# A change to a kernel

A Trainium2 kernel in Tile for eight cores. Each change is traced through the code before it is run; then its result is given, and at the end why.

## The inputs

From the reference program:

~~~python
D_MODEL = 1024
BATCH = 1
SEQ = 512
DEPTH = 2
N_MIXERS = 2
EXPAND = 2
D_INNER = EXPAND * D_MODEL
M_HEADS = 4
M_HEAD_DIM = D_INNER // M_HEADS
CONV_WIDTH = 4
G_HEADS = 4
G_KEY_DIM = D_INNER // 2
G_KEY_HEAD = G_KEY_DIM // G_HEADS
G_VAL_HEAD = D_INNER // G_HEADS
G_GATE_RANK = 16
G_GATE_TAU = 16.0
G_IN_WIDTH = 2 * G_KEY_DIM + 2 * D_INNER + G_GATE_RANK
CHUNK = 64
NORM_EPS = 1e-6
N_MLSTM_LAYERS = (DEPTH + 1) // 2
N_GLA_LAYERS = DEPTH // 2
kernel_name = 'hybrid_mlstm_gla_sandwich'
_drawn_inputs = setup_float32
def setup_float32(seed: int = 0) -> dict:
    key = jax.random.key(0)
    ks = jax.random.split(key, 24)
    nA, nB, E, D = N_MLSTM_LAYERS, N_GLA_LAYERS, D_INNER, D_MODEL
    def nrm(k, shape, scale=1.0):
        return jax.random.normal(k, shape, jnp.float32) * scale
    f_bias = jnp.linspace(3.0, 6.0, M_HEADS, dtype=jnp.float32)[None, :] + nrm(ks[10], (nA, M_HEADS), 0.1)
    i_bias = nrm(ks[11], (nA, M_HEADS), 0.1)
    return {
        'x': nrm(ks[0], (BATCH, SEQ, D)),
        'pre_norm_w': 1.0 + nrm(ks[1], (DEPTH, D), 0.02),
        'post_norm_w': 1.0 + nrm(ks[2], (DEPTH, D), 0.02),
        'm_w_in': nrm(ks[3], (nA, D, 2 * E), D ** -0.5),
        'm_conv_w': nrm(ks[4], (nA, CONV_WIDTH, E), CONV_WIDTH ** -0.5),
        'm_conv_b': nrm(ks[5], (nA, E), 0.02),
        'm_wq': nrm(ks[6], (nA, M_HEADS, M_HEAD_DIM, M_HEAD_DIM), M_HEAD_DIM ** -0.5),
        'm_wk': nrm(ks[7], (nA, M_HEADS, M_HEAD_DIM, M_HEAD_DIM), M_HEAD_DIM ** -0.5),
        'm_wv': nrm(ks[8], (nA, M_HEADS, M_HEAD_DIM, M_HEAD_DIM), M_HEAD_DIM ** -0.5),
        'm_w_gate': nrm(ks[9], (nA, 3 * E, 2 * M_HEADS), 0.1 * (3 * E) ** -0.5),
        'm_b_gate': jnp.concatenate([i_bias, f_bias], axis=-1),
        'm_norm_w': 1.0 + nrm(ks[12], (nA, E), 0.02),
        'm_skip': 1.0 + nrm(ks[13], (nA, E), 0.02),
        'm_w_out': nrm(ks[14], (nA, E, D), E ** -0.5),
        'g_w_in': nrm(ks[15], (nB, D, G_IN_WIDTH), D ** -0.5),
        'g_w_gate_up': nrm(ks[16], (nB, G_GATE_RANK, G_KEY_DIM), G_GATE_RANK ** -0.5),
        'g_b_gate': nrm(ks[17], (nB, G_KEY_DIM), 0.1),
        'g_norm_w': 1.0 + nrm(ks[18], (nB, E), 0.02),
        'g_w_out': nrm(ks[19], (nB, E, D), E ** -0.5),
    }
def setup_float32(seed=0):
    import zlib
    import numpy as np
    out = dict(_drawn_inputs(seed))
    spreads = {}
    factors = {}
    for name, (base, spread) in spreads.items():
        noise = np.random.default_rng([zlib.crc32(name.encode()), seed]).standard_normal(out[name].shape)
        drawn = base * np.exp(spread * noise) if base else spread * noise
        out[name] = __import__('jax').numpy.asarray(drawn.astype(out[name].dtype))
    for name, factor in factors.items():
        out[name] = (out[name] * factor).astype(out[name].dtype)
    return out
def setup_inputs():
    return {k: jnp.asarray(v).astype(jnp.bfloat16) for k, v in setup_float32(0).items()}
~~~

## The kernel

This version passes the check below.

~~~python
import math
import concourse.bass as bass
from concourse import mybir
from concourse.replica_groups import get_cc_xor_peer_info
ACT = mybir.ActivationFunctionType
ALU = mybir.AluOpType
AX = mybir.AxisListType
ET = mybir.EngineType
BF = mybir.dt.bfloat16
F32 = mybir.dt.float32
HEAD = ("core_a", "core_b")
ALL = ("core_a", "core_b", "hbm")
GROUPS = [list(range(8))]
EPS = 1e-6
T16 = 1.0 / 16
LNEXP = "natural_log_exp_and_others"
def input_shard_spec():
    return {
        "m_conv_w": (None, None, ALL),
        "m_conv_b": (None, ALL),
        "m_wq": (None, HEAD, None, None),
        "m_wk": (None, HEAD, None, None),
        "m_wv": (None, HEAD, None, None),
        "m_norm_w": (None, ALL),
        "m_skip": (None, ALL),
        "g_w_gate_up": (None, None, ALL),
        "g_b_gate": (None, ALL),
        "g_norm_w": (None, ALL),
    }
def kernel(tc, ins, outs):
    nc = tc.nc
    out = outs[0]
    ds = bass.ds
    with (
        tc.sbuf_pool(name="sb", bufs=1) as sb,
        tc.sbuf_pool(name="wk", bufs=2) as wk,
        tc.psum_pool(name="pa", bufs=6) as pa,
        tc.psum_pool(name="pm", bufs=1) as pm,
        tc.psum_pool(name="pw", bufs=1) as pwp,
        tc.manual_schedule(engines={ET.PE, ET.Activation, ET.DVE, ET.SP}),
    ):
        body(nc, tc, ins, out, ds, sb, wk, pa, pm, pwp)
def body(nc, tc, ins, out, ds, sb, wk, pa, pm, pwp):
    V, S, P, G = nc.vector, nc.scalar, nc.tensor, nc.gpsimd
    def big(shape=(128, 512), dt=F32):
        return pa.tile(list(shape), dt, name="a", tag="a")
    def after(inst, *earlier):
        for e in earlier:
            tc.add_manual_dep(inst.ins, e.ins.name, mybir.DependencyInfo(mybir.DependencyClass.Sync, mybir.DependencyReason.DATA), reason="dma order")
        return inst
    def kp(ap):
        return ap.rearrange("(k p) e -> p k e", p=128)
    def to_peer(cc, *sends):
        for arm in tc.SwitchCoreId([ET.Pool], n=128):
            pi = get_cc_xor_peer_info(arm.logical, 1)
            for dst, src, sem in sends:
                cc.remote_dma(dst, src, remote_sem=sem, pid=pi.peer_pid, routing_id=pi.peer_routing_id, dma_engine_mask=pi.peer_dma_mask)
        for dst, _, sem in sends:
            cc.wait_inc(sem, bin(pi.peer_dma_mask).count("1"), acquire=[dst])
    zz = sb.tile([128, 512], BF, name="zz")
    V.memset(zz[:], 0.0)
    idf = sb.tile([128, 128], F32, name="idf")
    G.memset(idf[:], 0.0)
    G.affine_select(out=idf[:], in_=idf[:], pattern=[[-1, 128]], compare_op=ALU.not_equal, fill=1.0, base=0, channel_multiplier=1)
    idb = sb.tile([128, 128], BF, name="idb")
    V.tensor_copy(out=idb[:], in_=idf[:])
    epst = sb.tile([128, 1], F32, name="epst")
    V.memset(epst[:], EPS)
    onf = sb.tile([128, 128], F32, name="onf")
    V.memset(onf[:], 1.0)
    onb = sb.tile([128, 128], BF, name="onb")
    V.memset(onb[:], 1.0)
    pk = sb.tile([128, 4, 516], BF, name="pk")
    pk2 = sb.tile([128, 4, 516], BF, name="pk2")
    V.memset(pk[:, :, 0:4], 0.0)
    xt = sb.tile([128, 4, 1024], BF, name="xt", tag="T_xt")
    v0 = sb.tile([8, 128], BF, name="v0")
    def load_x(n):
        return nc.sync.dma_start(out=xt[:, n, :], in_=ins["x"][0, n * 128:(n + 1) * 128, :])
    load_x(0)
    nc.sync.dma_start(out=v0[:], in_=ins["pre_norm_w"][0].rearrange("(r c) -> r c", c=128))
    lastx = load_x(1)
    v1 = sb.tile([5, 256], BF, name="v1")
    nc.sync.dma_start(out=v1[0:4, :], in_=ins["m_conv_w"][0])
    nc.sync.dma_start(out=v1[4:5, :], in_=ins["m_conv_b"][:, :])
    gpid = nc.gpsimd.partition_id()
    pid = nc.sync.partition_id()
    def offs(p):
        r = p % 2
        return p * 256, (p // 2) * 512 + (256 - r * 256), r * 256, 256 - r * 256
    own, _, lo, lx = offs(pid)
    gown, goth, glo, _ = offs(gpid)
    wu = sb.tile([128, 8, 256], BF, name="wu", tag="T_wu")
    win = kp(ins["m_w_in"][0])
    for h in range(2):
        nc.sync.dma_start(out=wu[:, 4 * h:4 * h + 4, :], in_=win[:, 4 * h:4 * h + 4, ds(own, 256)])
        load_x(2 + h)
    wg = sb.tile([128, 3, 4, 8], BF, name="wg")
    gw = ins["m_w_gate"][0].rearrange("(i h) g -> i h g", i=3)
    for o, c in ((gown, 0), (goth, 2)):
        for i in range(3):
            after(G.dma_start(out=wg[:, i, c:c + 2, :], in_=gw[i, ds(o, 256), :].rearrange("(k p) g -> p k g", p=128)), lastx)
    bgr = sb.tile([128, 8], BF, name="bgr")
    G.dma_start(out=bgr[:], in_=ins["m_b_gate"][0].partition_broadcast(128))
    v2 = sb.tile([16, 128], BF, name="v2")
    r = 0
    for src, rows in (
        (ins["m_norm_w"][0], 2), (ins["m_skip"][0], 2), (ins["g_norm_w"][0], 2), (ins["pre_norm_w"][1], 8),
    ):
        G.dma_start(out=v2[r:r + rows, :], in_=src.rearrange("(r c) -> r c", c=128))
        r += rows
    wq = sb.tile([128, 4, 256], BF, name="wq", tag="T_wq")
    wkk = sb.tile([128, 4, 256], BF, name="wkk", tag="T_wkk")
    wv = sb.tile([128, 4, 256], BF, name="wv")
    wqo = sb.tile([128, 2, 256], BF, name="wqo", tag="T_wqo")
    wko = sb.tile([128, 2, 256], BF, name="wko", tag="T_wko")
    wvo = sb.tile([128, 2, 256], BF, name="wvo", tag="T_wvo")
    for t, o, nm in ((wq, wqo, "m_wq"), (wkk, wko, "m_wk"), (wv, wvo, "m_wv")):
        a = kp(ins[nm][0, 0, ds(lo, 256), :])
        nc.sync.dma_start(out=t[:, 0:2, :], in_=a[:, :, ds(lo, 256)])
        nc.sync.dma_start(out=o[:], in_=a[:, :, ds(lx, 256)])
    wz = sb.tile([128, 8, 256], BF, name="wz", tag="T_wz")
    for t, nm in ((wq, "m_wq"), (wkk, "m_wk"), (wv, "m_wv")):
        nc.sync.dma_start(out=t[:, 2:4, :], in_=kp(ins[nm][0, 0, ds(lx, 256), :])[:, :, ds(lo, 256)])
    nc.sync.dma_start(out=wz[:], in_=win[:, :, ds(own + 2048, 256)])
    wo = sb.tile([128, 16, 1024], BF, name="wo")
    wod, wo_n = [], [0]
    def load_wo(n):
        for _ in range(n):
            c = wo_n[0]
            wo_n[0] += 1
            wod.append(after(
                nc.sync.dma_start(out=wo[:, c:c + 1, :], in_=kp(ins["m_w_out"][0, 128 * c:128 * (c + 1), :])),
                *wod[-2:-1]))
    xo = sb.tile([128, 512], BF, name="xo")
    pw = sb.tile([128, 2, 512], BF, name="pw")
    for h in range(2):
        nc.sync.dma_start(out=pw[h * 64:(h + 1) * 64, :, :], in_=ins["post_norm_w"][:, h * 512:(h + 1) * 512].partition_broadcast(64))
        nc.sync.dma_start(out=xo[h * 64:(h + 1) * 64, :], in_=ins["x"][0, ds(pid * 64, 64), h * 512:(h + 1) * 512])
    load_wo(4)
    o512 = sb.tile([128, 128], BF, name="o512")
    G.memset(o512[:], 1.0 / 512)
    tri = sb.tile([128, 128], F32, name="tri")
    G.affine_select(out=tri[:], in_=onf[:], pattern=[[1, 128]], compare_op=ALU.is_ge, fill=0.0, base=0, channel_multiplier=-1)
    zr = sb.tile([128, 512], F32, name="zr", tag="T_zr")
    G.memset(zr[:], 0.0)
    mbig = sb.tile([128, 128], F32, name="mbig")
    G.tensor_scalar(out=mbig[:], in0=tri[:], scalar1=-1e30, scalar2=1e30, op0=ALU.mult, op1=ALU.add)
    bg = sb.tile([128, 4, 2, 2], F32, name="bg")
    for u in range(2):
        G.tensor_scalar(out=bg[:, :, u, :], in0=bgr[:].rearrange("p (g h) -> p h g", g=2), scalar1=0.125, scalar2=None, op0=ALU.mult)
    comb = sb.tile([128, 128], F32, name="comb")
    G.memset(comb[:], 0.0)
    for b in (0, 64, -64):
        G.affine_select(out=comb[:], in_=comb[:], pattern=[[-1, 128]], compare_op=ALU.not_equal, fill=1.0 / 1024, base=b, channel_multiplier=1)
    trm = sb.tile([128, 128], F32, name="trm")
    G.tensor_scalar(out=trm[:], in0=tri[:], scalar1=-1.0, scalar2=None, op0=ALU.add)
    tri16 = sb.tile([128, 128], F32, name="tri16")
    G.tensor_scalar(out=tri16[:], in0=tri[:], scalar1=T16, scalar2=None, op0=ALU.mult)
    mcum = sb.tile([128, 128], BF, name="mcum")
    G.tensor_copy(out=mcum[:], in_=tri[:])
    mend = sb.tile([128, 128], BF, name="mend")
    G.tensor_scalar(out=mend[:], in0=tri[:], scalar1=-1.0, scalar2=1.0, op0=ALU.mult, op1=ALU.add)
    mmid = sb.tile([128, 128], BF, name="mmid")
    m64 = sb.tile([128, 128], BF, name="m64")
    for h in range(2):
        c = slice(64 * h, 64 * h + 64)
        G.tensor_tensor(out=mmid[:, c], in0=tri[:, c], in1=tri[:, 64 * h + 31:64 * h + 32].to_broadcast([128, 64]), op=ALU.subtract)
    t63 = tri[:, 63:64].to_broadcast([128, 64])
    G.tensor_tensor(out=m64[:, 0:64], in0=t63, in1=tri[:, 0:64], op=ALU.subtract)
    G.tensor_tensor(out=m64[:, 64:128], in0=tri[:, 64:128], in1=t63, op=ALU.subtract)
    o16 = sb.tile([128, 1], F32, name="o16")
    G.memset(o16[:], 0.0)
    G.affine_select(out=o16[:], in_=o16[:], pattern=[[-1, 1]], compare_op=ALU.not_equal, fill=1.0, base=-16, channel_multiplier=1)
    gr = sb.tile([128, 8, 32], BF, name="gr")
    G.memset(gr[:], 0.0)
    gup = sb.tile([128, 128], BF, name="gup")
    G.memset(gup[:], 0.0)
    apart = sb.tile([128, 1280], BF, name="apart")
    G.memset(apart[64:128, 0:512], 0.0)
    def warm(n, rhs=None):
        p = pwp.tile([128, 512], F32, name="w", tag="w")
        for _ in range(n):
            P.matmul(p[:], lhsT=zz[:, 0:128], rhs=zz[:] if rhs is None else rhs, start=True, stop=True)
    def rms_scale(ssq_ap, name, scale, n=1):
        l = wk.tile([128, n], F32, name="l" + name, tag="rl")
        S.activation(l[:], ssq_ap, ACT.Ln, bias=epst[:], scale=scale)
        e = wk.tile([128, n], F32, name="e" + name, tag="re")
        S.activation(e[:], l[:], ACT.Exp, scale=-0.5)
        return e
    S.preload_act_table_set(LNEXP)
    pre0 = sb.tile([128, 8], F32, name="pre0")
    cv = sb.tile([128, 2, 5], F32, name="cv")
    dg = sb.tile([128, 8, 128], BF, name="dg")
    ss = sb.tile([128, 4], F32, name="ss")
    hT = sb.tile([128, 8, 512], BF, name="hT", tag="T_hT")
    sqa = sb.tile([128, 1024], BF, name="sqa")
    sqb = sb.tile([128, 1024], BF, name="sqb")
    px = [[big((128, 4, 256), BF) for _ in range(2)] for _ in range(2)]
    pu = [big(), big()]
    def square(n):
        if n % 2 == 0:
            V.tensor_tensor_reduce(out=sqa[:], in0=xt[:, n, :], in1=xt[:, n, :], scale=1.0, scalar=0.0, op0=ALU.mult, op1=ALU.add, accum_out=ss[:, n:n + 1])
        else:
            S.activation(sqb[:], xt[:, n, :], ACT.Square, accum_out=ss[:, n:n + 1])
    def x_trans(n):
        for k in range(8):
            P.transpose(px[n // 2][k // 4][:, k % 4, (n % 2) * 128:(n % 2) * 128 + 128], xt[:, n, k * 128:(k + 1) * 128], idb[:])
    def x_evict(t, *ks):
        for k in ks:
            o, i_ = hT[:, k, 256 * t:256 * t + 256], px[t][k // 4][:, k % 4, :]
            if k < 4:
                V.tensor_scalar(out=o, in0=i_, scalar1=pre0[:, k:k + 1], scalar2=None, op0=ALU.mult)
            else:
                S.activation(o, i_, ACT.Copy, scale=pre0[:, k:k + 1])
    def u_own(t, *ks):
        for k in ks:
            for b in range(2):
                P.matmul(pu[b][:, 256 * t:256 * t + 256], lhsT=wu[:, k, b * 128:(b + 1) * 128], rhs=hT[:, k, 256 * t:256 * t + 256], start=(k == 0), stop=(k == 7))
    warm(6)
    square(0)
    x_trans(0)
    warm(1)
    pv0 = pm.tile([128, 8], BF, name="pv0", tag="m")
    P.transpose(pv0[:], v0[:], idb[0:8, 0:8])
    V.tensor_copy(out=pre0[:], in_=pv0[:])
    square(1)
    x_trans(1)
    x_evict(0, 0, 1, 2, 3, 4, 5, 6, 7)
    warm(1)
    pv1 = pm.tile([128, 2, 8], BF, name="pv1", tag="m")
    for b in range(2):
        P.transpose(pv1[:, b, 0:5], v1[:, b * 128:(b + 1) * 128], idb[0:5, 0:5])
    V.tensor_copy(out=cv[:], in_=pv1[:, :, 0:5])
    square(2)
    u_own(0, 0, 1, 2, 3)
    for b in range(2):
        for j in range(4):
            if b == 0:
                V.tensor_scalar(out=dg[:, j, :], in0=idb[:], scalar1=cv[:, b, j:j + 1], scalar2=None, op0=ALU.mult)
            else:
                S.activation(dg[:, 4 + j, :], idb[:], ACT.Copy, scale=cv[:, b, j:j + 1])
    x_trans(2)
    u_own(0, 4, 5, 6, 7)
    warm(1)
    square(3)
    x_trans(3)
    l = wk.tile([128, 4], F32, name="lx", tag="rl")
    S.activation(l[:], ss[:], ACT.Ln, bias=epst[:], scale=1.0 / 1024)
    rs = sb.tile([128, 4], BF, name="rs")
    S.activation(rs[:], l[:], ACT.Exp, scale=-0.5)
    x_evict(1, 0, 1, 2, 3, 4, 5, 6, 7)
    warm(1)
    idv = idf[:].unsqueeze(1).to_broadcast([128, 4, 128])
    dr = sb.tile([128, 4, 128], BF, name="dr")
    V.tensor_tensor(out=dr[:], in0=idb[:].unsqueeze(1).to_broadcast([128, 4, 128]), in1=rs[:].unsqueeze(2).to_broadcast([128, 4, 128]), op=ALU.mult)
    u_own(1, 0, 1, 2, 3, 4)
    prb = big()
    P.matmul(prb[:], lhsT=onb[:], rhs=dr[:].rearrange("p a b -> p (a b)"), start=True, stop=True)
    u_own(1, 5, 6, 7)
    rb = sb.tile([128, 512], F32, name="rb", tag="T_rb")
    S.activation(rb[:], prb[:], ACT.Copy)
    S.preload_act_table_set("silu_and_others")
    def proj(w, col, n_k, rhs):
        p = big()
        for k in range(n_k):
            P.matmul(p[:], lhsT=w[:, k, col:col + 128], rhs=rhs(k), start=(k == 0), stop=(k == n_k - 1))
        return p
    def hk0(k):
        return hT[:, k, :]
    def wtrans(nm, w, o):
        p = big((128, 4, 256), BF)
        for e in range(4):
            for d in range(2):
                P.transpose(p[:, e, d * 128:(d + 1) * 128], w[:, d, e * 128:(e + 1) * 128] if e < 2 else o[:, d, (e - 2) * 128:(e - 1) * 128], idb[:])
        return sb.tile([128, 4, 256], BF, name="wT" + nm, tag="T_wT" + nm), p
    wT = [wtrans("q", wq, wqo), wtrans("k", wkk, wko), wtrans("v", wv, wvo)]
    for b in range(2):
        V.tensor_tensor(out=pk[:, b, 4:516], in0=pu[b][:], in1=rb[:], op=ALU.mult)
    for t, p in wT:
        V.tensor_copy(out=t[:], in_=p[:])
    for b in range(2):
        pc = big()
        for j in range(4):
            P.matmul(pc[:], lhsT=dg[:, b * 4 + j, :], rhs=pk[:, b, 1 + j:513 + j], start=(j == 0), stop=(j == 3))
        S.activation(pk[:, 2 + b, 4:516], pc[:], ACT.Silu, bias=cv[:, b, 4:5])
    S.preload_act_table_set(LNEXP)
    qk = sb.tile([128, 4, 512], BF, name="qk", tag="T_qk")
    qk2 = sb.tile([128, 4, 512], BF, name="qk2", tag="T_qk2")
    glr = sb.tile([128, 8, 8], F32, name="glr")
    rec = sb.tile([128, 3, 8, 64], BF, name="rec", tag="T_rec")
    bcr = sb.tile([128, 2, 2, 8, 64], BF, name="bcr", tag="T_bcr")
    cm = tc.collective(replica_groups=GROUPS, shared_outs=[pk2[:], glr[:], qk2[:], rec[:], bcr[:]], sems=7)
    cc = cm.__enter__()
    sm = cc.sems
    to_peer(cc, *[(pk2[:, 2 * h:2 * h + 2], pk[:, 2 * h:2 * h + 2], sm[h]) for h in range(2)])
    def uT(d, a, n):
        return (pk if d < 2 else pk2)[:, d % 2, 4 + a:4 + a + n]
    def uck(d):
        return (pk if d < 2 else pk2)[:, 2 + d % 2, 4:516]
    pqk = [big() for _ in range(4)]
    def qk_mm(i, *d_s):
        w = wq if i < 2 else wkk
        for d in d_s:
            P.matmul(pqk[i][:], lhsT=w[:, d, (i % 2) * 128:(i % 2) * 128 + 128], rhs=uck(d), start=(d == 0), stop=(d == 3))
    pg = pm.tile([128, 2, 2, 8], F32, name="pg", tag="m")
    for d in range(2):
        for i in range(2):
            for e in range(4):
                P.matmul(pg[:, 0, d, :], lhsT=wT[i][0][:, e, d * 128:(d + 1) * 128], rhs=wg[:, i, e, :], start=(i + e == 0), stop=(i == 1 and e == 3))
        for e in range(4):
            P.matmul(pg[:, 1, d, :], lhsT=wT[2][0][:, e, d * 128:(d + 1) * 128], rhs=wg[:, 2, e, :], start=(e == 0), stop=(e == 3))
    wgd = sb.tile([128, 4, 4, 2, 2], BF, name="wgd")
    for u in range(2):
        V.tensor_copy(out=wgd[:, :, :, u, :], in_=pg[:].rearrange("p a d (g h) -> p (a d) h g", g=2))
    for i in range(4):
        qk_mm(i, 0)
    pgt = pm.tile([128, 4, 16], F32, name="pgt", tag="m")
    for t in range(4):
        for i in range(4):
            s = (0, 1, 2, 3)[i]
            P.matmul(pgt[:, t, :], lhsT=pk[:, s, 4 + t * 128:4 + (t + 1) * 128], rhs=wgd[:, (s + 2) % 4].rearrange("p a b c -> p (a b c)"), start=(i == 0), stop=(i == 3))
    gl = sb.tile([128, 8, 4, 2], F32, name="gl")
    V.tensor_tensor(
        out=gl[:], in0=pgt[:].rearrange("p t (s g) -> p s t g", g=2),
        in1=bg[:].rearrange("p h u g -> p (h u) g").unsqueeze(2).to_broadcast([128, 8, 4, 2]), op=ALU.add)
    inc = cc.remote_dma_broadcast_einops(glr[:], gl[:].rearrange("p s t g -> p (s t g)"), remote_sem=sm[2], rearrange="R p (S f) -> S p R f", sizes={"f": 8})
    cc.wait_inc(sm[2], inc, acquire=[glr[:]])
    for i in range(4):
        qk_mm(i, 1)
    pv2 = pm.tile([128, 16], BF, name="pv2", tag="m")
    P.transpose(pv2[:, 0:14], v2[0:14, :], idb[0:14, 0:14])
    vec = sb.tile([128, 14], F32, name="vec")
    V.tensor_copy(out=vec[:], in_=pv2[:, 0:14])
    mns, gnw, pre1 = sb.tile([128, 4], F32, name="mns"), vec[:, 4:6], vec[:, 6:14]
    V.tensor_scalar(out=mns[:], in0=vec[:, 0:4], scalar1=0.5, scalar2=None, op0=ALU.mult)
    ucs = sb.tile([128, 2, 512], BF, name="ucs", tag="T_ucs")
    for b in range(2):
        G.tensor_scalar(out=ucs[:, b, :], in0=pk[:, 2 + b, 4:516], scalar1=mns[:, 2 + b:3 + b], scalar2=None, op0=ALU.mult)
    gs = sb.tile([128, 4, 2], F32, name="gs")
    for i in (0, 2, 1, 3):
        qk_mm(i, 2, 3)
        if i < 2:
            S.activation(qk[:, i, :], pqk[i][:], ACT.Copy)
        else:
            V.tensor_copy(out=qk[:, i, :], in_=pqk[i][:])
        if i == 2:
            V.tensor_reduce(out=gs[:].rearrange("p a b -> p (a b)"), in_=glr[:].rearrange("p r f -> p f r"), axis=AX.X, op=ALU.add)
            ga = sb.tile([128, 4], F32, name="ga")
            V.scalar_tensor_tensor(out=ga[:], in0=gs[:, :, 1], scalar=-1.0, in1=gs[:, :, 1], op0=ALU.mult, op1=ALU.max)
    S.activation(ga[:], ga[:], ACT.Exp, scale=-1.0)
    S.activation(ga[:], ga[:], ACT.Ln, bias=1.0)
    lf = sb.tile([128, 4], F32, name="lf")
    V.scalar_tensor_tensor(out=lf[:], in0=gs[:, :, 1], scalar=0.0, in1=ga[:], op0=ALU.min, op1=ALU.subtract)
    to_peer(cc, (qk2[:], qk[:], sm[3]))
    wod.append(cc.last_trigger)
    load_wo(12)
    S.preload_act_table_set("exp_and_others")
    vs = sb.tile([128, 4, 256], BF, name="vs", tag="T_vs")
    pvs = [big((128, 2, 256)) for _ in range(2)]
    def v_blk0(*bs):
        for s in bs:
            for d in range(4):
                P.matmul(pvs[s // 2][:, s % 2, :], lhsT=uT(d, s * 128, 128), rhs=wv[:, d, :], start=(d == 0), stop=(d == 3))
    v_blk0(0, 1)
    S.activation(vs[:, 0:2, :], pvs[0][:], ACT.Copy)
    lfs = sb.tile([128, 4], F32, name="lfs")
    V.tensor_tensor_scan(out=lfs[:], data0=lf[:], data1=zr[:, 0:4], initial=0.0, op0=ALU.add, op1=ALU.add)
    pF = pm.tile([128, 4], F32, name="pF", tag="m")
    P.matmul(pF[:], lhsT=trm[:], rhs=lf[:], start=True, stop=False)
    P.matmul(pF[:], lhsT=onf[:], rhs=lfs[:], start=False, stop=True)
    fs = sb.tile([128, 4], F32, name="fs")
    aa = sb.tile([128, 4], F32, name="aa")
    V.tensor_sub(out=aa[:], in0=gs[:, :, 0], in1=pF[:])
    V.tensor_copy(out=fs[:], in_=pF[:])
    df = sb.tile([128, 4, 128], F32, name="df", tag="T_df")
    G.tensor_tensor(out=df[:], in0=idv, in1=fs[:].unsqueeze(2).to_broadcast([128, 4, 128]), op=ALU.mult)
    da = sb.tile([128, 4, 128], BF, name="da", tag="T_da")
    pA = big()
    ms = sb.tile([128, 4, 128], F32, name="ms", tag="T_ms")
    msf = ms[:].rearrange("p a b -> p (a b)")
    md = sb.tile([128, 4, 128], F32, name="md", tag="T_md")
    v_blk0(2)
    for h in range(2):
        b = slice(2 * h, 2 * h + 2)
        V.tensor_tensor(out=da[:, b], in0=idb[:].unsqueeze(1).to_broadcast([128, 2, 128]), in1=aa[:, b].unsqueeze(2).to_broadcast([128, 2, 128]), op=ALU.mult)
        P.matmul(pA[:, 256 * h:256 * h + 256], lhsT=onb[:], rhs=da[:, b].rearrange("p a b -> p (a b)"), start=True, stop=True)
    aw = sb.tile([128, 4], F32, name="aw")
    V.tensor_scalar(out=aw[:], in0=aa[:], scalar1=-0.5 * math.log(512.0), scalar2=None, op0=ALU.add)
    v_blk0(3)
    S.activation(vs[:, 2:4, :], pvs[1][:], ACT.Copy)
    V.tensor_tensor_scan(out=msf[:, 0:256], data0=pA[:, 0:256], data1=zr[:, 0:256], initial=0.0, op0=ALU.max, op1=ALU.max)
    V.tensor_tensor_scan(out=msf[:, 256:512], data0=pA[:, 256:512], data1=zr[:, 0:256], initial=msf[:, 255:256], op0=ALU.max, op1=ALU.max)
    for h in range(2):
        b = slice(2 * h, 2 * h + 2)
        V.tensor_tensor(out=md[:, b], in0=ms[:, b], in1=mbig[:].unsqueeze(1).to_broadcast([128, 2, 128]), op=ALU.add)
    ws = []
    for j in range(4):
        n = 512 - 128 * j
        w = sb.tile([128, n], F32, name=f"w{j}", tag=f"w{j}")
        if j < 3:
            S.activation(w[:, 128:n], msf[:, 128 * (j + 1):512], ACT.Exp, bias=aw[:, j:j + 1], scale=-1.0)
        S.activation(w[:, 0:128], md[:, j, :], ACT.Exp, bias=aw[:, j:j + 1], scale=-1.0)
        ws.append(w)
    pS = [big() for _ in range(4)]
    def s_mm(j, src, first):
        n = 512 - 128 * j
        for e in range(2):
            P.matmul(pS[j][:, 0:n], lhsT=src[:, 2 + e, j * 128:(j + 1) * 128], rhs=src[:, e, 128 * j:512], start=(first and e == 0), stop=(not first and e == 1))
    for j in range(4):
        s_mm(j, qk, True)
    sws = []
    for j in range(4):
        n = 512 - 128 * j
        s_mm(j, qk2, False)
        sw = sb.tile([128, n], BF, name=f"sw{j}", tag=f"sw{j}")
        V.tensor_tensor(out=sw[:], in0=pS[j][:, 0:n], in1=ws[j][:], op=ALU.mult)
        sws.append(sw)
    pFb = big()
    P.matmul(pFb[:], lhsT=onf[:], rhs=df[:].rearrange("p a b -> p (a b)"), start=True, stop=True)
    em = sb.tile([128, 512], F32, name="em", tag="T_em")
    V.tensor_tensor(out=em[:], in0=pFb[:], in1=msf, op=ALU.add)
    V.tensor_scalar(out=em[:], in0=em[:], scalar1=-40.0, scalar2=None, op0=ALU.max)
    S.activation(em[:], em[:], ACT.Exp, scale=-2.0)
    zt = [sb.tile([128, 512], F32, name=f"zt{b}", tag=f"T_wT{'qk'[b]}") for b in range(2)]
    sz = sb.tile([128, 2, 512], BF, name="sz", tag="T_sz")
    bc = sb.tile([128, 2, 2, 512], BF, name="bc", tag="T_bc")
    pz = [big()]
    def z_mm(b, *ks):
        for k in ks:
            P.matmul(pz[b][:], lhsT=wz[:, k, 128 * b:128 * b + 128], rhs=hT[:, k, :], start=(k == 0), stop=(k == 7))
    def z_act(b):
        V.tensor_tensor(out=zt[b][:], in0=pz[b][:], in1=rb[:], op=ALU.mult)
    def z_tanh(b):
        S.activation(sz[:, b, :], zt[b][:], ACT.Tanh, scale=0.5)
    def z_use(b):
        V.scalar_tensor_tensor(out=sz[:, b, :], in0=sz[:, b, :], scalar=1.0, in1=zt[b][:], op0=ALU.add, op1=ALU.mult)
        V.tensor_scalar(out=bc[:, b, 0, :], in0=sz[:, b, :], scalar1=mns[:, b:b + 1], scalar2=None, op0=ALU.mult)
        V.tensor_tensor(out=bc[:, b, 1, :], in0=ucs[:, b, :], in1=sz[:, b, :], op=ALU.mult)
        inc = cc.remote_dma_broadcast_einops(bcr[:, b], bc[:, b], remote_sem=sm[5 + b], rearrange="R p c (S t) -> S p c R t")
        cc.wait_inc(sm[5 + b], inc, acquire=[bcr[:, b]])
        return cc.last_trigger
    z_mm(0, 0, 1)
    pd, pn0, pn1 = big(), big(), big()
    for x, p in enumerate((pd, pn0, pn1)):
        for j in range(4):
            P.matmul(p[:, 128 * j:512], lhsT=onb[:] if x == 0 else vs[:, j, 128 * x - 128:128 * x], rhs=sws[j][:], start=(j == 0), stop=(j == 3))
    pay = sb.tile([128, 3, 512], BF, name="pay", tag="T_pay")
    d2 = sb.tile([128, 512], F32, name="d2", tag="T_da")
    S.activation(d2[:], pd[:], ACT.Square)
    V.tensor_tensor(out=pay[:, 2, :], in0=d2[:], in1=em[:], op=ALU.max)
    S.activation(pay[:, 0, :], pn0[:], ACT.Copy)
    V.tensor_copy(out=pay[:, 1, :], in_=pn1[:])
    inc = cc.remote_dma_broadcast_einops(rec[:], pay[:], remote_sem=sm[4], rearrange="R p c (S t) -> S p c R t")
    cc.wait_inc(sm[4], inc, acquire=[rec[:]])
    z_mm(0, 2, 3, 4, 5, 6, 7)
    z_act(0)
    z_tanh(0)
    pz.append(big())
    z_mm(1, 0, 1, 2, 3, 4, 5, 6, 7)
    z_use(0)
    z_act(1)
    gin = kp(ins["g_w_in"][0])
    gq = sb.tile([128, 8, 128], BF, name="gq", tag="T_wq")
    gk = sb.tile([128, 8, 128], BF, name="gk", tag="T_wkk")
    gv = sb.tile([128, 8, 256], BF, name="gv", tag="T_wz")
    gz = sb.tile([128, 8, 256], BF, name="gz", tag="T_wu")
    junk = sb.tile([128, 512], F32, name="junk", tag="T_ms")
    s4 = sb.tile([128, 12], F32, name="s4")
    s5 = sb.tile([128, 12], F32, name="s5")
    fin = sb.tile([128, 2, 8, 256], BF, name="fin", tag="T_xt")
    def head_mean(src, name, p):
        i = 0
        for k in range(2):
            v = src[:, k].rearrange("p (h c) t -> p c h t", c=2)
            for c in range(2):
                P.matmul(p[:], lhsT=o512[:], rhs=v[:, c], start=(i == 0), stop=(i == 3))
                i += 1
        return p
    def hb(ap):
        return ap.unsqueeze(2).to_broadcast([128, 4, 2, 64])
    def hv(ap):
        return ap.rearrange("p (h c) t -> p h c t", c=2)
    sqn = sb.tile([128, 2, 8, 64], BF, name="sqn", tag="T_sqn")
    for k in range(2):
        V.tensor_tensor(out=sqn[:, k], in0=rec[:, k], in1=rec[:, k], op=ALU.mult)
    pmu = head_mean(rec[:, 0:2], "pmu", pm.tile([128, 4, 64], F32, name="pmu", tag="m"))
    pms = head_mean(sqn, "pms", big((128, 4, 64)))
    mu2 = sb.tile([128, 4, 64], F32, name="mu2")
    S.activation(mu2[:], pmu[:], ACT.Square)
    mu = sb.tile([128, 4, 64], BF, name="mu")
    S.activation(mu[:], pmu[:], ACT.Copy)
    z_tanh(1)
    S.preload_act_table_set(LNEXP)
    dn = rec[:, 2].rearrange("p (h c) t -> p c h t", c=2)[:, 0]
    epd = sb.tile([128, 4, 64], F32, name="epd")
    V.tensor_scalar(out=epd[:], in0=dn, scalar1=EPS, scalar2=None, op0=ALU.mult)
    va = sb.tile([128, 4, 64], F32, name="va", tag="T_va")
    yT = sb.tile([128, 2, 8, 64], BF, name="yT", tag="T_yT")
    V.tensor_tensor(out=va[:], in0=pms[:], in1=mu2[:], op=ALU.subtract)
    V.scalar_tensor_tensor(out=va[:], in0=va[:], scalar=0.0, in1=epd[:], op0=ALU.max, op1=ALU.add)
    rst = sb.tile([128, 4, 64], BF, name="rst", tag="T_rst")
    S.activation(va[:], va[:], ACT.Ln)
    S.activation(rst[:], va[:], ACT.Exp, scale=-0.5)
    for k in range(2):
        G.tensor_tensor(out=hv(yT[:, k]), in0=hv(rec[:, k]), in1=hb(mu[:]), op=ALU.subtract)
    ztrig = z_use(1)
    cm.__exit__(None, None, None)
    for k in range(2):
        V.tensor_tensor(out=yT[:, k], in0=yT[:, k], in1=bcr[:, k, 0], op=ALU.mult)
        V.tensor_tensor(out=hv(yT[:, k]), in0=hv(yT[:, k]), in1=hb(rst[:]), op=ALU.mult)
        V.tensor_tensor(out=yT[:, k], in0=yT[:, k], in1=bcr[:, k, 1], op=ALU.add)
    after(nc.sync.dma_start(out=gr[:, :, 0:16], in_=gin[:, :, 6144:6160]), ztrig)
    nc.sync.dma_start(out=gq[:], in_=gin[:, :, ds(pid * 128, 128)])
    nc.sync.dma_start(out=gk[:], in_=gin[:, :, ds(pid * 128 + 1024, 128)])
    for g in range(4):
        nc.sync.dma_start(out=gup[32 * g:32 * g + 16, :], in_=ins["g_w_gate_up"][0])
    nc.sync.dma_start(out=gup[16:17, :], in_=ins["g_b_gate"][0:1, :])
    nc.sync.dma_start(out=gz[:], in_=gin[:, :, ds(own + 4096, 256)])
    go = sb.tile([128, 16, 1024], BF, name="go")
    god = [nc.sync.dma_start(out=gv[:], in_=gin[:, :, ds(own + 2048, 256)])]
    def load_go(n, depth, *first):
        for i in range(n):
            c = len(god) - 1
            d = nc.sync.dma_start(out=go[:, c:c + 1, :], in_=kp(ins["g_w_out"][0, 128 * c:128 * (c + 1), :]))
            god.append(after(d, *(first if i == 0 and first else god[-depth:-depth + 1])))
    load_go(2, 9)
    warm(13, sqn[:, 0].rearrange("p r t -> p (r t)"))
    V.memset(fin[:], 0.0)
    CUT = ((0, 224), (224, 448), (448, 512))
    def out_proj(y, w):
        ps = [big((128, hi - lo_)) for lo_, hi in CUT]
        def part(c, k):
            lo_, hi = CUT[c]
            for r_ in range(8):
                for h in range(2):
                    P.matmul(ps[c][64 * h:64 * h + 64, :], lhsT=y[:, k, r_, :], rhs=w[:, 2 * r_ + k, 512 * h + lo_:512 * h + hi], start=(k + r_ == 0), stop=(k == 1 and r_ == 7))
        for c, k in ((0, 0), (1, 0), (0, 1), (1, 1), (2, 0), (2, 1)):
            part(c, k)
        return ps
    def part_sums(c, ps, l, tp, s):
        lo_, hi = CUT[c]
        S.activation(junk[:, lo_:hi], ps[c][:], ACT.Square, accum_out=s[:, 4 * c:4 * c + 1])
        V.tensor_tensor(out=tp[:, lo_:hi], in0=ps[c][:], in1=pw[:, l, lo_:hi], op=ALU.mult)
    S.activation(junk[:], xo[:], ACT.Square, accum_out=s4[:, 3:4])
    po = out_proj(yT, wo)
    tp = sb.tile([128, 512], F32, name="tp", tag="T_md")
    jk2 = sb.tile([128, 512], F32, name="jk2", tag="T_em")
    jk3 = sb.tile([128, 512], F32, name="jk3", tag="w0")
    for c, (lo_, hi) in enumerate(CUT):
        part_sums(c, po, 0, tp, s4)
        S.activation(jk3[:, lo_:hi], tp[:, lo_:hi], ACT.Square, accum_out=s4[:, 4 * c + 1:4 * c + 2])
        V.tensor_tensor_reduce(out=jk2[:, lo_:hi], in0=tp[:, lo_:hi], in1=xo[:, lo_:hi], scale=2.0, scalar=0.0, op0=ALU.mult, op1=ALU.add, accum_out=s4[:, 4 * c + 2:4 * c + 3])
    warm(3)
    pc = pm.tile([128, 4], F32, name="pc", tag="m")
    for c in range(3):
        P.matmul(pc[:, 0:4 - (c > 0)], lhsT=comb[:], rhs=s4[:, 4 * c:4 * c + 4 - (c > 0)], start=(c == 0), stop=(c == 2))
    r1 = rms_scale(pc[:, 0:1], "o0", 1.0)
    c4 = sb.tile([128, 4], F32, name="c4")
    V.tensor_copy(out=c4[:], in_=pc[:])
    cq = sb.tile([128, 2], F32, name="cq")
    V.scalar_tensor_tensor(out=cq[:, 0:1], in0=c4[:, 1:2], scalar=r1[:], in1=c4[:, 2:3], op0=ALU.mult, op1=ALU.add)
    V.scalar_tensor_tensor(out=cq[:, 1:2], in0=cq[:, 0:1], scalar=r1[:], in1=c4[:, 3:4], op0=ALU.mult, op1=ALU.add)
    V.tensor_scalar(out=cq[:, 1:2], in0=cq[:, 1:2], scalar1=0.0, scalar2=None, op0=ALU.max)
    x1 = sb.tile([128, 512], F32, name="x1")
    V.scalar_tensor_tensor(out=x1[:], in0=tp[:], scalar=r1[:], in1=xo[:], op0=ALU.mult, op1=ALU.add)
    r2 = rms_scale(cq[:, 1:2], "h1", 1.0)
    warm(6)
    hx = sb.tile([128, 512], BF, name="hx")
    V.tensor_scalar(out=hx[:], in0=x1[:], scalar1=r2[:], scalar2=None, op0=ALU.mult)
    hg = sb.tile([128, 2, 8, 4, 64], BF, name="hg", tag="T_hT")
    ho = sb.tile([128, 2, 4, 64], BF, name="ho")
    ph = big((128, 4, 2, 64), BF)
    for j in range(4):
        P.transpose(ph[:, j].rearrange("p a b -> p (a b)"), hx[:, j * 128:(j + 1) * 128], idb[:])
    for h in range(2):
        V.tensor_tensor(
            out=ho[:, h], in0=ph[:, :, h, :],
            in1=pre1[:, 4 * h:4 * h + 4].unsqueeze(2).to_broadcast([128, 4, 64]), op=ALU.mult)
    hgs = [hg[:, h] for h in range(2)]
    with tc.collective(replica_groups=GROUPS, shared_outs=[hg[:]], sems=2) as cc:
        sems = cc.sems
        incs = [cc.remote_dma_broadcast_einops(hgs[h], ho[:, h], remote_sem=sems[h], repeat="R p k t -> S p R k t") for h in range(2)]
        atrig = cc.last_trigger
        for h in range(2):
            cc.wait_inc(sems[h], incs[h], acquire=[hgs[h]])
    warm(6)
    load_go(11, 3, atrig)
    def h1(k):
        return hg[:, k // 4, :, k % 4, :]
    pr = big()
    pgg = [big((128, 2, 128)) for _ in range(2)]
    pq, pkk = big(), big()
    def r_mm(k):
        g = k % 4
        P.matmul(pr[32 * g:32 * g + 32, :], lhsT=gr[:, k, :], rhs=h1(k), start=(k < 4), stop=(k >= 4))
    def one(p, w, k):
        P.matmul(p[:], lhsT=w[:, k, :], rhs=h1(k), start=(k == 0), stop=(k == 7))
    def qk1(*ks):
        for k in ks:
            one(pq, gq, k)
            one(pkk, gk, k)
    for k in range(4):
        r_mm(k)
    qk1(0, 1)
    for k in range(4, 8):
        r_mm(k)
    rsb = sb.tile([128, 512], BF, name="rsb", tag="T_va")
    mn = sb.tile([128, 4, 128], BF, name="mn", tag="T_df")
    ab = sb.tile([128, 4, 128], F32, name="ab", tag="T_rb")
    mi = sb.tile([128, 4, 128], F32, name="mi", tag="T_zr")
    hb2 = [slice(0, 2), slice(2, 4)]
    for t in range(2):
        V.tensor_scalar(out=rsb[:, 256 * t:256 * t + 256], in0=pr[:, 256 * t:256 * t + 256], scalar1=o16[:], scalar2=None, op0=ALU.add)
    qk1(2)
    for t in range(2):
        for b in range(2):
            c = 256 * t + 128 * b
            P.matmul(pgg[t][:, b, :], lhsT=rsb[:, c:c + 128], rhs=gup[:], start=True, stop=True)
    for t in range(2):
        S.activation(ab[:, hb2[t]], pgg[t][:], ACT.Abs)
    for t in range(2):
        V.tensor_scalar(out=mi[:, hb2[t]], in0=pgg[t][:], scalar1=0.0, scalar2=None, op0=ALU.min)
    for t in range(2):
        S.activation(ab[:, hb2[t]], ab[:, hb2[t]], ACT.Exp, scale=-1.0)
    for t in range(2):
        S.activation(ab[:, hb2[t]], ab[:, hb2[t]], ACT.Ln, bias=1.0)
        V.tensor_tensor(out=mn[:, hb2[t]], in0=mi[:, hb2[t]], in1=ab[:, hb2[t]], op=ALU.subtract)
    for k in range(3, 8):
        one(pq, gq, k)
    vv = sb.tile([128, 4, 256], BF, name="vv", tag="T_yT")
    def v_blk(p, b, lo_=0, hi=8):
        for k in range(lo_, hi):
            for h in range(2):
                P.matmul(p[64 * h:64 * h + 64, b % 2, :], lhsT=hg[:, k // 4, 2 * b + h, k % 4, :], rhs=gv[:, k, :], start=(k == 0), stop=(k == 7))
    pv_0 = pm.tile([128, 2, 256], F32, name="pv_0", tag="m")
    def bt(name, tag=None):
        return sb.tile([128, 512], BF, name=name, tag=tag or name)
    eq, ek, eql, ekl, e64 = bt("eq", "T_wqo"), bt("ek", "T_wko"), bt("eql", "T_wvo"), bt("ekl"), bt("e64")
    qo, ko, ql, kl, x64 = bt("qo", "T_wTq"), bt("ko", "T_wTk"), bt("ql", "T_wTv"), bt("kl", "w0"), bt("x64", "sw0")
    fe = sb.tile([128, 4], F32, name="fe")
    def ex(dst, p, s=T16):
        S.activation(dst, p[:].rearrange("p a b -> p (a b)"), ACT.Exp, scale=s)
    def halves(t, u):
        return t[:].rearrange("p (b u t) -> p b u t", u=2, t=64)[:, :, u, :]
    pcu, pen, pmid, p64 = [big((128, 4, 128)) for _ in range(4)]
    for t in range(2):
        for p, m in ((pcu, mcum), (pen, mend), (pmid, mmid), (p64, m64)):
            for b in (2 * t, 2 * t + 1):
                P.matmul(p[:, b, :], lhsT=mn[:, b, :], rhs=m[:], start=True, stop=True)
    q1 = sb.tile([128, 512], BF, name="q1", tag="T_da")
    k1 = sb.tile([128, 512], BF, name="k1", tag="T_vs")
    V.tensor_copy(out=q1[:], in_=pq[:])
    for k in range(3, 8):
        one(pkk, gk, k)
    V.tensor_copy(out=k1[:], in_=pkk[:])
    ex(eq[:], pcu)
    S.activation(fe[:], pcu[:, :, 127], ACT.Exp, scale=T16)
    ex(ek[:], pen)
    ex(eql[:], pmid)
    ex(ekl[:], pmid, -T16)
    ex(e64[:], p64)
    V.tensor_tensor(out=qo[:], in0=q1[:], in1=eq[:], op=ALU.mult)
    V.tensor_tensor(out=ko[:], in0=k1[:], in1=ek[:], op=ALU.mult)
    kx = {}
    for (i, j, src) in ((2, 0, None), (3, 1, None), (3, 0, (2, 0))):
        t = sb.tile([128, 128], BF, name=f"kx{i}{j}")
        V.tensor_scalar(out=t[:], in0=ko[:, j * 128:(j + 1) * 128] if src is None else kx[src][:], scalar1=fe[:, i - 1:i], scalar2=None, op0=ALU.mult)
        kx[(i, j)] = t
    V.tensor_tensor(out=ql[:], in0=q1[:], in1=eql[:], op=ALU.mult)
    V.tensor_tensor(out=kl[:], in0=k1[:], in1=ekl[:], op=ALU.mult)
    V.tensor_tensor(out=halves(x64, 0), in0=halves(k1, 0), in1=halves(e64, 0), op=ALU.mult)
    V.tensor_tensor(out=halves(x64, 1), in0=halves(q1, 1), in1=halves(e64, 1), op=ALU.mult)
    v_blk(pv_0, 0)
    v_blk(pv_0, 1)
    pv_1 = pwp.tile([128, 2, 256], F32, name="pv_1", tag="w")
    pof = [big((128, 3, 128)), big((128, 3, 128))]
    offb = ((1, 0), (2, 0), (3, 0), (2, 1), (3, 1), (3, 2))
    for x, (i, j) in enumerate(offb):
        l = ko[:, 128 * j:128 * j + 128] if i == j + 1 else kx[(i, j)][:]
        P.matmul(pof[x // 3][:, x % 3, :], lhsT=l, rhs=qo[:, i * 128:(i + 1) * 128], start=True, stop=True)
    for x in range(2):
        S.activation(apart[:, 512 + 384 * x:896 + 384 * x], pof[x][:].rearrange("p a b -> p (a b)"), ACT.Copy, scale=T16)
    v_blk(pv_1, 2, 0, 4)
    pdi = big((128, 4, 128))
    for j in range(4):
        c0 = 128 * j
        for (r0, t0, l, rr) in (
            (0, 0, kl[:, c0:c0 + 64], ql[:, c0:c0 + 64]),
            (64, 64, kl[:, c0 + 64:c0 + 128], ql[:, c0 + 64:c0 + 128]),
            (0, 64, x64[:, c0:c0 + 64], x64[:, c0 + 64:c0 + 128]),
        ):
            P.matmul(pdi[r0:r0 + 64, j, t0:t0 + 64], lhsT=l, rhs=rr, start=True, stop=True)
    ad = apart[:, 0:512].rearrange("p (j t) -> p j t", j=4)
    V.tensor_tensor(out=ad[0:64], in0=pdi[0:64], in1=tri16[0:64, :].unsqueeze(1).to_broadcast([64, 4, 128]), op=ALU.mult)
    adi = V.tensor_tensor(out=ad[64:128, :, 64:128], in0=pdi[64:128, :, 64:128], in1=tri16[64:128, 64:128].unsqueeze(1).to_broadcast([64, 4, 64]), op=ALU.mult)
    S.preload_act_table_set("silu_and_others")
    S.activation(vv[:, 0:2, :], pv_0[:], ACT.Copy)
    arec = sb.tile([128, 1280], BF, name="arec", tag="T_qk2")
    b1r = sb.tile([128, 2, 8, 64], BF, name="b1r", tag="T_bcr")
    ro = sb.tile([128, 2, 8, 64], BF, name="ro", tag="T_rec")
    sg = sb.tile([128, 2, 512], BF, name="sg", tag="T_sz")
    b1 = sb.tile([128, 2, 512], BF, name="b1", tag="T_bc")
    oy = sb.tile([128, 2, 512], BF, name="oy", tag="T_pay")
    a2a = "R p (S t) -> S p R t"
    pgz = [big()]
    def gz_mm(d, *ks):
        for k in ks:
            P.matmul(pgz[d][:], lhsT=gz[:, k, d * 128:d * 128 + 128], rhs=h1(k), start=(k == 0), stop=(k == 7))
    def gz_act(d):
        S.activation(sg[:, d, :], pgz[d][:], ACT.Silu)
        V.tensor_scalar(out=b1[:, d, :], in0=sg[:, d, :], scalar1=gnw[:, d:d + 1], scalar2=None, op0=ALU.mult)
    with tc.collective(replica_groups=GROUPS, shared_outs=[arec[:], b1r[:], ro[:], fin[:]], sems=7) as cc:
        sm = cc.sems
        acol = (slice(512, 1280), slice(0, 512))
        to_peer(cc, *[(arec[:, c], apart[:, c], sm[x]) for x, c in ((0, acol[0]), (6, acol[1]))])
        load_go(3, 2, adi)
        v_blk(pv_1, 2, 4, 8)
        v_blk(pv_1, 3)
        S.activation(vv[:, 2:4, :], pv_1[:], ACT.Copy)
        gz_mm(0, *range(4))
        pgz.append(big())
        py = [big(), big()]
        def o_mm(e, c, n, j, t, start, stop):
            P.matmul(py[e][:, 128 * t:128 * t + 128 * n], lhsT=vv[:, j, e * 128:(e + 1) * 128], rhs=arec[:, c:c + 128 * n], start=start, stop=stop)
        for c in acol:
            V.tensor_tensor(out=arec[:, c], in0=arec[:, c], in1=apart[:, c], op=ALU.add)
        for e in range(2):
            o_mm(e, 512, 3, 0, 1, True, False)
            o_mm(e, 896, 2, 1, 2, False, False)
            o_mm(e, 1152, 1, 2, 3, False, False)
        for e in range(2):
            for j in range(4):
                o_mm(e, 128 * j, 1, j, j, False, j == 3)
        S.activation(oy[:, 0, :], py[0][:], ACT.Copy)
        V.tensor_copy(out=oy[:, 1, :], in_=py[1][:])
        inc = cc.remote_dma_broadcast_einops(ro[:], oy[:], remote_sem=sm[2], rearrange="R p c (S t) -> S p c R t")
        cc.wait_inc(sm[2], inc, acquire=[ro[:]])
        gz_mm(0, 4, 5, 6, 7)
        gz_act(0)
        inc = cc.remote_dma_broadcast_einops(b1r[:, 0], b1[:, 0, :], remote_sem=sm[1], rearrange=a2a)
        cc.wait_inc(sm[1], inc, acquire=[b1r[:, 0]])
        gz_mm(1, *range(8))
        S.activation(sg[:, 1, :], pgz[1][:], ACT.Silu)
        sq1 = sb.tile([128, 2, 8, 64], BF, name="sq1", tag="T_sqn")
        for k in range(2):
            V.tensor_tensor(out=sq1[:, k], in0=ro[:, k], in1=ro[:, k], op=ALU.mult)
        V.tensor_scalar(out=b1[:, 1, :], in0=sg[:, 1, :], scalar1=gnw[:, 1:2], scalar2=None, op0=ALU.mult)
        S.preload_act_table_set(LNEXP)
        inc = cc.remote_dma_broadcast_einops(b1r[:, 1], b1[:, 1, :], remote_sem=sm[3], rearrange=a2a)
        cc.wait_inc(sm[3], inc, acquire=[b1r[:, 1]])
        warm(4)
        pr1 = head_mean(sq1, "pr1", pm.tile([128, 4, 64], F32, name="pr1", tag="m"))
        va1 = sb.tile([128, 4, 64], F32, name="va1", tag="T_va")
        rst1 = sb.tile([128, 4, 64], BF, name="rst1", tag="T_rst")
        S.activation(va1[:], pr1[:], ACT.Ln, bias=epst[:])
        S.activation(rst1[:], va1[:], ACT.Exp, scale=-0.5)
        y1 = sb.tile([128, 2, 8, 64], BF, name="y1", tag="T_ms2")
        V.tensor_tensor(out=y1[:, 0], in0=ro[:, 0], in1=b1r[:, 0], op=ALU.mult)
        for k in range(2):
            V.tensor_tensor(out=hv(y1[:, k]), in0=hv(ro[:, k] if k else y1[:, k]), in1=hb(rst1[:]), op=ALU.mult)
        V.tensor_tensor(out=y1[:, 1], in0=y1[:, 1], in1=b1r[:, 1], op=ALU.mult)
        warm(4, sq1[:, 0].rearrange("p r t -> p (r t)"))
        po1 = out_proj(y1, go)
        tp1 = sb.tile([128, 512], F32, name="tp1", tag="T_md")
        for c in range(3):
            part_sums(c, po1, 1, tp1, s5)
        pc1 = pm.tile([128, 1], F32, name="pc1", tag="m")
        for x in range(3):
            P.matmul(pc1[:], lhsT=comb[:], rhs=s5[:, 4 * x:4 * x + 1], start=(x == 0), stop=(x == 2))
        r3 = rms_scale(pc1[:], "o1", 1.0)
        xb = sb.tile([128, 2, 256], BF, name="xb")
        for c in range(2):
            x_ = slice(256 * c, 256 * c + 256)
            V.scalar_tensor_tensor(out=xb[:, c, :], in0=tp1[:, x_], scalar=r3[:], in1=x1[:, x_], op0=ALU.mult, op1=ALU.add)
            S.activation(fin[:, c, 0, :], xb[:, c, :], ACT.Copy)
        for arm in tc.SwitchCoreId([ET.Pool], n=128):
            me = arm.logical % 8
            peers = [get_cc_xor_peer_info(arm.logical, r_) for r_ in range(1, 8)]
            for c in range(2):
                if me:
                    pi = peers[me - 1]
                    cc.remote_dma(fin[:, c, me, :], xb[:, c, :], remote_sem=sm[4 + c], pid=pi.peer_pid, routing_id=pi.peer_routing_id, dma_engine_mask=pi.peer_dma_mask)
                else:
                    cc.wait_inc(sm[4 + c], sum(bin(p.peer_dma_mask).count("1") for p in peers), acquire=[fin[:, c, 1:8, :]])
    ov = out[0].rearrange("(r t) (h c f) -> h c t r f", t=64, h=2, c=2)
    for c in range(2):
        for h in range(2):
            nc.sync.dma_start(out=ov[h, c], in_=fin[64 * h:64 * h + 64, c])
~~~

## The check

Each version is built for the chip and then run in the instruction-level simulator with its race detector on. The run must end, and the outputs must be finite and agree with the reference within bounds. A version can fail by a data race, a semaphore race, a deadlock, NaN or inf, wrong values, a read of memory that it has not written, or a refusal by the build. The simulator fills memory that was never written with NaN and refuses most reads of bytes that still belong to an earlier tile. Tile gives a tile its slot at its first write; tiles of one tag take their slots in the order in which the code first writes them, while other ready work may be reordered; a deadlock over slots is found when the kernel is built. The race detector takes semaphore waits and drains, with what follows from them, as order. Queue order serves between TensorE's matmuls and transposes, except in the row-tile case below; on another engine it does not order a compute instruction's write after an earlier compute instruction's read, whatever the distance. It also counts as data races, when nothing orders them, two engines on one PSUM bank and 32-partition quadrant, reads included; two matmuls from different row tiles of one tiling mode into one bank and quadrant; and two Pool instructions in which different Q7 cores both read or both write the same 16 partitions, the cores being counted from each operand's start partition. A wait on an engine's compute instruction covers its earlier compute instructions. Most reads of SBUF or PSUM bytes last written under another tensor's name are refused, padding included.

## Change 1, to the kernel above

~~~diff
--- before.py
+++ after.py
@@ -535,7 +535,7 @@
             for r_ in range(8):
                 for h in range(2):
                     P.matmul(ps[c][64 * h:64 * h + 64, :], lhsT=y[:, k, r_, :], rhs=w[:, 2 * r_ + k, 512 * h + lo_:512 * h + hi], start=(k + r_ == 0), stop=(k == 1 and r_ == 7))
-        for c, k in ((0, 0), (1, 0), (0, 1), (1, 1), (2, 0), (2, 1)):
+        for c, k in ((0, 0), (1, 0), (2, 0), (0, 1), (1, 1), (2, 1)):
             part(c, k)
         return ps
     def part_sums(c, ps, l, tp, s):
@@ -740,25 +740,27 @@
         gz_act(0)
         inc = cc.remote_dma_broadcast_einops(b1r[:, 0], b1[:, 0, :], remote_sem=sm[1], rearrange=a2a)
         cc.wait_inc(sm[1], inc, acquire=[b1r[:, 0]])
+        S.preload_act_table_set(LNEXP)
         gz_mm(1, *range(8))
-        S.activation(sg[:, 1, :], pgz[1][:], ACT.Silu)
+        ez = sb.tile([128, 512], F32, name="ez", tag="T_em")
+        S.activation(ez[:], pgz[1][:], ACT.Exp, scale=-1.0)
+        S.activation(ez[:], ez[:], ACT.Ln, bias=1.0)
         sq1 = sb.tile([128, 2, 8, 64], BF, name="sq1", tag="T_sqn")
         for k in range(2):
             V.tensor_tensor(out=sq1[:, k], in0=ro[:, k], in1=ro[:, k], op=ALU.mult)
-        V.tensor_scalar(out=b1[:, 1, :], in0=sg[:, 1, :], scalar1=gnw[:, 1:2], scalar2=None, op0=ALU.mult)
-        S.preload_act_table_set(LNEXP)
-        inc = cc.remote_dma_broadcast_einops(b1r[:, 1], b1[:, 1, :], remote_sem=sm[3], rearrange=a2a)
-        cc.wait_inc(sm[3], inc, acquire=[b1r[:, 1]])
-        warm(4)
         pr1 = head_mean(sq1, "pr1", pm.tile([128, 4, 64], F32, name="pr1", tag="m"))
         va1 = sb.tile([128, 4, 64], F32, name="va1", tag="T_va")
         rst1 = sb.tile([128, 4, 64], BF, name="rst1", tag="T_rst")
         S.activation(va1[:], pr1[:], ACT.Ln, bias=epst[:])
         S.activation(rst1[:], va1[:], ACT.Exp, scale=-0.5)
+        S.activation(sg[:, 1, :], ez[:], ACT.Exp, scale=-1.0)
         y1 = sb.tile([128, 2, 8, 64], BF, name="y1", tag="T_ms2")
         V.tensor_tensor(out=y1[:, 0], in0=ro[:, 0], in1=b1r[:, 0], op=ALU.mult)
         for k in range(2):
             V.tensor_tensor(out=hv(y1[:, k]), in0=hv(ro[:, k] if k else y1[:, k]), in1=hb(rst1[:]), op=ALU.mult)
+        V.scalar_tensor_tensor(out=b1[:, 1, :], in0=pgz[1][:], scalar=gnw[:, 1:2], in1=sg[:, 1, :], op0=ALU.mult, op1=ALU.mult)
+        inc = cc.remote_dma_broadcast_einops(b1r[:, 1], b1[:, 1, :], remote_sem=sm[3], rearrange=a2a)
+        cc.wait_inc(sm[3], inc, acquire=[b1r[:, 1]])
         V.tensor_tensor(out=y1[:, 1], in0=y1[:, 1], in1=b1r[:, 1], op=ALU.mult)
         warm(4, sq1[:, 0].rearrange("p r t -> p (r t)"))
         po1 = out_proj(y1, go)
~~~

### Trace

1. Hunks, in order.
   - `out_proj`: part order becomes (0,0),(1,0),(2,0),(0,1),(1,1),(2,1). It touches three tag-"a" PSUM tiles, in both calls.
   - `preload_act_table_set(LNEXP)` moves ahead of `gz_mm(1, ...)`.
   - The second Silu is replaced by `ez` (F32 [128,512], tag T_em), with Exp then Ln in place.
   - The old `b1[:, 1, :]` scaling, the sm[3] send and wait, and one `warm(4)` leave their place.
   - `sg[:, 1, :]` is now Exp of `ez` with scale -1, after `rst1`.
   - `b1[:, 1, :]` becomes a `scalar_tensor_tensor` on `pgz[1]`; the sm[3] send and wait follow it.

2. Does the new part order spoil accumulation? Each c is its own tile and bank. For c=2, k=0, r_=0, h=0 the flag is start=True on partitions 0-63, and h=1 starts on 64-127. A `first_mm` clears only its own bank and the quadrants written, as the Trainium skill's PSUM page says, so h=1 leaves h=0's quadrants alone. A middle trip (c=2, k=0, r_=4) has neither flag; the last (k=1, r_=7) stops. Contraction is over 128 partitions, so these are column tiles of one row tile. Interleaving three banks loses no partial sum.

3. Can the three tiles get slots? First-write order is still ps[0], ps[1], ps[2]. In the first call `pms`, `pz[0]` and `pz[1]` have their readers earlier in the code. In the second, `pgz[1]` lives until the new DVE multiply, which the code places before `out_proj`. Even with it held, 3+1 is at most 6, and the `py` tiles were read by the `oy` copies. No slot wait points forward.

4. Tag T_em holds `em`, then `jk2`, then `ez`, each 2048 bytes per partition. The last `jk2` access is the layer-0 `tensor_tensor_reduce`, far earlier; Tile's release orders the ACT write after it. `ez` is fully written by Exp before Ln reads it, and Ln before the last Exp. No space is added.

5. Which table is active? The last Silu is now `gz_act(0)`, ahead of the preload on the manually ordered ACT stream. After it come Exp, Ln, Ln, Exp, Exp, then Square and Copy in `part_sums` and the tail. The same kinds run under LNEXP in layer 0. The removed preload leaves nothing on Silu tables.

6. Is the formula Silu? ez = ln(1+exp(-z)); sg = exp(-ez) = 1/(1+exp(-z)); b1 = (z·gnw)·sg. That equals silu(z)·gnw. z comes from an RMS-normed input and weights of scale D^-0.5, so it is about unit size and exp(-z) stays far below overflow. bf16 rounding of `sg` is comparable to the rounding before.

7. Operands of the new multiply: one PSUM tensor input, one bf16 SBUF input, one [128,1] fp32 scalar from `vec`, a bf16 SBUF output, all starting at partition 0. VectorE may take one tensor from PSUM, so it is legal.

8. Do ACT and DVE meet on `pgz[1]`'s bank? ACT reads it only in the first Exp. DVE needs `sg[:, 1]`, written two dependent ACT steps later, so its wait covers that read. PE's last write precedes the Exp through its own dependency. The bank stays quiet.

9. The moved send. `b1[:, 1]` is written by DVE before the send reads it; the earlier send covers `b1[:, 0]`, other bytes. `b1r[:, 1]` is read only by the `y1[:, 1]` multiply, still after `wait_inc(sm[3], ..., acquire=[b1r[:, 1]])`. Peers' early writes go to that half while `y1[:, 0]` reads the other. sm[3] has one group of increments and one wait.

10. Could cores wait on one another? The send now sits behind `y1` and `rst1`, which need `ro` (sm[2]) and `b1r[:, 0]` (sm[1]). Every core issues both earlier, from work needing no sm[3]. PE's k=0 parts need only `y1[:, 0]`; k=1 needs the wait. The graph has no cycle.

11. Removed `warm(4)`: its tile was never read and no wait rests on it. The later `warm(4, sq1...)` takes tag "w" after `pv_1`, whose reader was the `vv` copy. `pr1` in tag "m" follows `pv_0`, also already read.

12. Weighing: no fault stands. The riskiest new access is DVE's late read of `pgz[1]`, closed by its dependence on `sg[:, 1]` and by its place before `out_proj`. The forecast is a pass.

Verdict before the run: it passes the check (chance of passing: 91 in 100).

### Result

The version passed the check.

## Why change 1 passed

A near version deadlocked:

~~~text
concourse.bass_interp.DeadlockException: Deadlock detected!
Tile ez_1836 (needed by I-1837, InstActivation from kernel.py::746) is waiting for a slot of tag 'T_ms' of pool 'sb' (bufs=1); all of that tag's slots are held by junk_1070.
If the tiles on a line above must be live at the same time, raise bufs= for their tag or give some of them another tag.
Core 0, ins I-1838, InstActivation from kernel.py::747 deadlocked waiting for instruction I-1837, InstActivation from kernel.py::746 to complete in instruction I-1838
Core 0, ins I-1849, InstActivation from kernel.py::754 deadlocked waiting for instruction I-1838, InstActivation from kernel.py::747 to start in instruction I-1849
[cut]
~~~

From that version to this one:

~~~diff
--- before.py
+++ after.py
@@ -743,5 +743,5 @@
         S.preload_act_table_set(LNEXP)
         gz_mm(1, *range(8))
-        ez = sb.tile([128, 512], F32, name="ez", tag="T_ms")
+        ez = sb.tile([128, 512], F32, name="ez", tag="T_em")
         S.activation(ez[:], pgz[1][:], ACT.Exp, scale=-1.0)
         S.activation(ez[:], ez[:], ACT.Ln, bias=1.0)
~~~

The easiest place to break was the slot for the new tile: `ez = sb.tile([128, 512], F32, name="ez", tag="T_em")`. Pool `sb` has bufs=1, so `ez` gets its slot only once the previous tile of its tag has had its last access. T_em is taken by `em`, then `jk2`. `jk2` is last written by the `tensor_tensor_reduce` in the layer-0 loop over `CUT`, and nothing later names it, so the slot is free when `S.activation(ez[:], pgz[1][:], ACT.Exp, scale=-1.0)` runs.

The near version differs only in `tag="T_ms"`. That slot belongs to `junk`, which `part_sums(c, po1, 1, tp1, s5)` still writes in layer 1 through `S.activation(junk[:, lo_:hi], ...)`. Those Squares come after `ez` in the Activation order and need `po1`, which needs `y1[:, 1]`, hence `b1[:, 1, :]`, `sg` and `ez` itself. The message agrees: `ez_1836` waits for a slot "held by junk_1070", and I-1838 waits for I-1837. The rule, that a one-slot tag cannot pass on while its tile has accesses still to come, is shown by the message and the code.

The formula, the single PSUM input of `scalar_tensor_tensor` and the moved send also hold.

On a chip. No chip run of this version is shown, and a pass in the simulator leaves that open.

The trace in hindsight. The forecast was right. Step 4 decided it: it named `em`, `jk2`, `ez` as the tag's order and the layer-0 `tensor_tensor_reduce` as the last `jk2` access, which is exactly what the near version lacked for `junk`. Recounted: 512 fp32 are 2048 bytes per partition, and the three `po1` tiles plus `pgz[1]` make 4 of 6 PSUM slots. No step's conclusion is false, though step 5's list leaves out the Ln and Exp of `rms_scale(pc1[:], "o1", 1.0)`, which run between the Squares and the Copies under the same LNEXP set. The closing step ranked the late read of `pgz[1]` as riskiest, while the near run shows the tag choice to be a real hazard; step 4 had closed it. The pass settles in the simulator the doubts on the new Silu form, the bank order on `pgz[1]` and the later sm[3] send.

To carry over. When a new tile borrows a one-slot tag, find the last access of the tile now holding it, helper functions called later included, and check that no such access follows or depends on the new tile's first write.
